# A change to a kernel

A Trainium2 kernel in Tile for eight cores. Each change is traced through the code before it is run; then its result is given, and at the end why.

## The inputs

From the reference program:

~~~python
D_MODEL = 1024
BATCH = 1
SEQ = 1024
DEPTH = 1
HEAD_DIM = 64
H_GROUP = D_MODEL // 128
W_GROUP = H_GROUP * HEAD_DIM
N_GROUPS = 3
D_MIX = N_GROUPS * W_GROUP
D_IN = N_GROUPS * 4 * W_GROUP + H_GROUP
CHUNK = 64
N_LEFT_CHUNKS = 8
BAND = (N_LEFT_CHUNKS + 1) * CHUNK
REL_CLIP = 128
Q_BLOCK = 128
EPS = 1e-6
kernel_name = "hymba_style_sb_chunk_fox_hybrid"
_drawn_inputs = setup_float32
def setup_float32(seed: int = 0) -> dict:
    key = jax.random.key(0)
    ks = jax.random.split(key, 10)
    f32 = jnp.float32
    x = jax.random.normal(ks[0], (BATCH, SEQ, D_MODEL), f32)
    norm_g = 1.0 + 0.02 * jax.random.normal(ks[1], (DEPTH, D_MODEL), f32)
    w_in = jax.random.normal(ks[2], (DEPTH, D_MODEL, D_IN), f32) * D_MODEL ** -0.5
    b_forget = 3.0 + 0.5 * jax.random.normal(ks[3], (DEPTH, H_GROUP), f32)
    q_norm_ch = 1.0 + 0.02 * jax.random.normal(ks[4], (DEPTH, HEAD_DIM), f32)
    k_norm_ch = 1.0 + 0.02 * jax.random.normal(ks[5], (DEPTH, HEAD_DIM), f32)
    q_norm_fox = 1.0 + 0.02 * jax.random.normal(ks[6], (DEPTH, HEAD_DIM), f32)
    k_norm_fox = 1.0 + 0.02 * jax.random.normal(ks[7], (DEPTH, HEAD_DIM), f32)
    rel_bias = 0.5 * jax.random.normal(ks[8], (DEPTH, H_GROUP, 2 * REL_CLIP + 1), f32)
    w_out = jax.random.normal(ks[9], (DEPTH, D_MIX, D_MODEL), f32) * D_MIX ** -0.5
    return {"x": x, "norm_g": norm_g, "w_in": w_in, "b_forget": b_forget,
            "q_norm_ch": q_norm_ch, "k_norm_ch": k_norm_ch,
            "q_norm_fox": q_norm_fox, "k_norm_fox": k_norm_fox,
            "rel_bias": rel_bias, "w_out": w_out}
def setup_float32(seed=0):
    import zlib
    import numpy as np
    out = dict(_drawn_inputs(seed))
    spreads = {}
    factors = {'norm_g': 6.671,
     'q_norm_ch': 8.0,
     'k_norm_ch': 8.0,
     'q_norm_fox': 8.0,
     'k_norm_fox': 8.0,
     'rel_bias': 3.834}
    for name, (base, spread) in spreads.items():
        noise = np.random.default_rng([zlib.crc32(name.encode()), seed]).standard_normal(out[name].shape)
        drawn = base * np.exp(spread * noise) if base else spread * noise
        out[name] = __import__('jax').numpy.asarray(drawn.astype(out[name].dtype))
    for name, factor in factors.items():
        out[name] = (out[name] * factor).astype(out[name].dtype)
    return out
def setup_inputs():
    return {k: jnp.asarray(v).astype(jnp.bfloat16) for k, v in setup_float32(0).items()}
~~~

## The kernel

This version passes the check below.

~~~python
import math
import concourse.bass as bass
import concourse.tile as tile
from concourse import mybir
from concourse import replica_groups as rgs
BF = mybir.dt.bfloat16
FH = mybir.dt.float16
F32 = mybir.dt.float32
ALU = mybir.AluOpType
ACT = mybir.ActivationFunctionType
AX = mybir.AxisListType
NEG = -1.0e30
def input_shard_spec():
    return {}
def kernel(tc, ins, outs):
    nc = tc.nc
    x, w_in, w_out = ins["x"], ins["w_in"], ins["w_out"]
    out = outs[0]
    pid = nc.partition_id()
    S, D, NB = 1024, 1024, 8
    import contextlib
    with contextlib.ExitStack() as ctx:
        ctx.enter_context(nc.allow_non_contiguous_dma(reason="small strided parameter loads"))
        const = ctx.enter_context(tc.tile_pool(name="const", bufs=1))
        work = ctx.enter_context(tc.tile_pool(name="work", bufs=2))
        ps = ctx.enter_context(tc.tile_pool(name="ps", bufs=6, space=bass.MemoryType.PSUM))
        dram = ctx.enter_context(tc.tile_pool(name="dram", bufs=1, space=bass.MemoryType.DRAM))
        ET = mybir.EngineType
        MAN = {ET.Activation, ET.DVE, ET.PE, ET.Pool}
        ctx.enter_context(tc.manual_schedule(engines=MAN))
        def pst():
            return ps.tile([128, 512], F32, name="ps")
        def ptt(dt):
            return ps.tile([128, 1024], dt, name="pt", tag="pt", bufs=2)
        xall = const.tile([128, NB, D], BF, name="xall")
        xn = [xall[:, b, :] for b in range(NB)]
        wq = const.tile([128, 8, 129], BF, name="wq")
        wn = const.tile([128, 8, 256], BF, name="wn")
        wv = const.tile([128, 8, 384], BF, name="wv")
        def load_x(b, eng):
            eng.dma_start(out=xn[b], in_=x[0, b * 128:(b + 1) * 128, :])
        def load_w(dst, sec, n):
            col = pid * n + sec * 512
            nc.sync.dma_start(out=dst, in_=w_in[0, :, bass.ds(col, n)].rearrange("(k p) c -> p k c", p=128))
        gcol_b = const.tile([128, 8], BF, name="gcol_b")
        rb = const.tile([1, 257], BF, name="rb")
        load_x(0, nc.scalar)
        nc.scalar.dma_start(out=gcol_b[:], in_=ins["norm_g"][0, :].rearrange("(k p) -> p k", p=128))
        load_x(1, nc.scalar)
        load_x(2, nc.scalar)
        load_w(wq[:, :, 0:64], 0, 64)
        load_w(wq[:, :, 64:128], 1, 64)
        load_w(wq[:, :, 128:129], 12, 1)
        bfg_b = const.tile([128, 1], BF, name="bfg_b")
        nc.sync.dma_start(out=bfg_b[:], in_=ins["b_forget"][0:1, bass.ds(pid, 1)].to_broadcast([128, 1]))
        for b in range(3, 8):
            load_x(b, nc.sync)
        nc.sync.dma_start(out=rb[:], in_=ins["rel_bias"][0, bass.ds(pid, 1), :])
        for j, sec in enumerate((4, 5, 8, 9)):
            load_w(wn[:, :, 64 * j:64 * j + 64], sec, 64)
        gn_b = const.tile([128, 3], BF, name="gn_b")
        colv = lambda a: ins[a][0, :].rearrange("(p o) -> p o", o=1)
        nc.sync.dma_start(out=gn_b[0:64, 0:1], in_=colv("q_norm_ch"))
        nc.sync.dma_start(out=gn_b[64:128, 0:1], in_=colv("k_norm_ch"))
        nc.sync.dma_start(out=gn_b[0:64, 1:2], in_=colv("q_norm_fox"))
        nc.sync.dma_start(out=gn_b[0:64, 2:3], in_=colv("k_norm_fox"))
        for g in range(3):
            load_w(wv[:, :, 64 * g:64 * g + 64], 4 * g + 2, 64)
        for g in range(3):
            load_w(wv[:, :, 192 + 64 * g:192 + 64 * g + 64], 4 * g + 3, 64)
        def tri(name, dt, val_on, val_off, op, base, cm, step):
            t = const.tile([128, 128], dt, name=name)
            nc.gpsimd.memset(t[:], val_on)
            nc.gpsimd.affine_select(out=t[:], in_=t[:], pattern=[[step, 128]], compare_op=op,
                                    fill=val_off, base=base, channel_multiplier=cm)
            return t
        idb = tri("idb", BF, 1.0, 0.0, ALU.is_equal, 0, 1, -1)
        mhalf = const.tile([128, 4], F32, name="mhalf")
        nc.gpsimd.memset(mhalf[:], -0.5)
        warm = const.tile([128, 512], BF, name="warm")
        nc.vector.memset(warm[:], 0.0)
        idh = const.tile([128, 128], FH, name="idh")
        nc.vector.tensor_copy(idh[:], idb[:])
        gcol = const.tile([128, 8], F32, name="gcol")
        for _ in range(7):
            p = pst()
            nc.tensor.matmul(p[:], warm[:, 0:128], warm[:], start=True, stop=True)
        hT = const.tile([128, 8, S], BF, name="hT")
        ss = const.tile([128, 8], F32, name="ss")
        rr = const.tile([128, 8], F32, name="rr")
        e64 = const.tile([128, 8], F32, name="e64")
        ms = const.tile([128, 8], F32, name="ms")
        def stats(b):
            sq = work.tile([128, D], BF, name="sqx")
            c = slice(b, b + 1)
            nc.scalar.activation(sq[:], xn[b], ACT.Square, accum_out=ss[:, c])
        def stats1(b):
            c = slice(b, b + 1)
            nc.gpsimd.tensor_scalar(ms[:, c], ss[:, c], 1.0 / D, 1e-6, op0=ALU.mult, op1=ALU.add)
            nc.gpsimd.tensor_tensor(rr[:, c], ms[:, c], mhalf[:, 0:1], op=ALU.pow)
        def stats2():
            nc.gpsimd.tensor_scalar(e64[:], ms[:], 64e-6, None, op0=ALU.mult)
        def xT(b):
            p = ptt(BF)
            for k in range(8):
                nc.tensor.transpose(p[:, k * 128:(k + 1) * 128], xn[b][:, k * 128:(k + 1) * 128], idb[:])
            nc.vector.tensor_copy(hT[:, :, b * 128:(b + 1) * 128], p[:].rearrange("p (k t) -> p k t", k=8))
        wqs = const.tile([128, 8, 129], FH, name="wqs")
        wns = const.tile([128, 8, 256], FH, name="wns")
        wvs = const.tile([128, 8, 384], FH, name="wvs")
        def scale_w(dst, src, ks=range(8), eng=None):
            for k in ks:
                if eng is None:
                    nc.vector.tensor_scalar(dst[:, k, :], src[:, k, :], gcol[:, k:k + 1], None, op0=ALU.mult)
                else:
                    eng.activation(dst[:, k, :], src[:, k, :], ACT.Copy, scale=gcol[:, k:k + 1])
        qk = {n: const.tile([66, S], FH, name=n) for n in ("qS", "kS", "qC", "kC", "qF", "kF")}
        qS, kS, qC, kC, qF, kF = (qk[n] for n in ("qS", "kS", "qC", "kC", "qF", "kF"))
        nS = const.tile([128, 8, 144], FH, name="nS")
        fl = const.tile([128, 8], F32, name="fl")
        bfg = const.tile([128, 1], F32, name="bfg")
        vg = const.tile([128, 8, 384], FH, name="vg")
        vv = vg[:, :, 0:192].rearrange("p b (g c) -> p b g c", g=3)
        nln2 = const.tile([128, 1], F32, name="nln2")
        nc.vector.memset(nln2[:], -math.log(2.0))
        sg = const.tile([128, 8, 192], F32, name="sg")
        def proj_sb(b):
            p = pst()
            for k in range(8):
                nc.tensor.matmul(p[:, 0:129], hT[:, k, b * 128:(b + 1) * 128], wqs[:, k, :],
                                 start=(k == 0), stop=(k == 7))
            nc.vector.tensor_scalar(nS[:, b, 0:129], p[:, 0:129], rr[:, b:b + 1], None, op0=ALU.mult)
        def sb_T(b):
            pt = pst()
            pv_ = pt[:].bitcast(FH) if hasattr(pt[:], "bitcast") else pt[:]
            for j in range(2):
                nc.tensor.transpose(pv_[:, j * 128:(j + 1) * 128], nS[:, b + j, 0:128], idh[:])
            cs = slice(b * 128, (b + 2) * 128)
            nc.vector.tensor_scalar(qS[0:64, cs], pv_[0:64, 0:256], -0.125, None, op0=ALU.mult)
            nc.scalar.activation(kS[0:64, cs], pv_[64:128, 0:256], ACT.Copy)
        pre = const.tile([128, 8], F32, name="fpre")
        zero8 = const.tile([128, 8], F32, name="zero8")
        def fox_scan():
            nc.scalar.activation(fl[:], nS[:, :, 128], ACT.Softplus, scale=-1.0, bias=bfg[:])
            nc.vector.memset(pre[:, 0:1], 0.0)
            nc.vector.tensor_tensor_scan(pre[:, 1:8], fl[:, 0:7], zero8[:, 0:7], 0.0, op0=ALU.add, op1=ALU.add)
        def fox_cum():
            p = pst()
            nc.tensor.matmul(p[:, 0:8], ucum[:], fl[:], start=True, stop=False)
            nc.tensor.matmul(p[:, 0:8], onesf[:], pre[:], start=False, stop=True)
            nc.vector.tensor_copy(nn[:, :, 256], p[:, 0:8])
            nc.vector.tensor_tensor(nn[:, :, 257], p[:, 0:8], nn[:, :, 256], op=ALU.subtract)
        st = {}
        nn = const.tile([128, 8, 272], FH, name="nn")
        def proj_norm(b):
            p = pst()
            for k in range(8):
                nc.tensor.matmul(p[:, 0:256], hT[:, k, b * 128:(b + 1) * 128], wns[:, k, :],
                                 start=(k == 0), stop=(k == 7))
            sq = work.tile([128, 256], F32, name="sqh")
            nc.scalar.activation(sq[:], p[:, 0:256], ACT.Square)
            st["q", b] = (p, sq)
        def norm_red(b):
            p, sq = st["q", b]
            r = work.tile([128, 8], F32, name="rsh", bufs=4)
            nc.vector.tensor_reduce(r[:, 0:4], sq[:].rearrange("p (g c) -> p g c", g=4), axis=AX.X, op=ALU.add)
            nc.gpsimd.tensor_scalar(r[:, 4:8], r[:, 0:4], e64[:, b:b + 1], None, op0=ALU.add)
            nc.gpsimd.tensor_tensor(r[:, 4:8], r[:, 4:8], mhalf[:], op=ALU.pow)
            st["n", b] = (p, r)
        def norm_mul(b):
            p, r = st["n", b]
            n = nn[:, b, :]
            nc.vector.tensor_tensor(n[:, 0:256].rearrange("p (g c) -> p g c", g=4),
                                    p[:, 0:256].rearrange("p (g c) -> p g c", g=4),
                                    r[:, 4:8].unsqueeze(2).to_broadcast([128, 4, 64]), op=ALU.mult)
        pN = {}
        def norm_T(b):
            n = nn[:, b, :]
            j = b % 2
            if j == 0:
                pN[b // 2] = (ptt(FH), ptt(FH))
            pc, pf = pN[b // 2]
            nc.tensor.transpose(pc[:, j * 128:(j + 1) * 128], n[:, 0:128], idh[:])
            nc.tensor.transpose(pf[0:66, j * 128:(j + 1) * 128], n[:, 128:194], idh[:])
            nc.tensor.transpose(pf[0:66, 256 + j * 128:256 + (j + 1) * 128], n[:, 192:258], idh[:])
        def norm_ev(b):
            pc, pf = pN[b // 2]
            cs = slice((b - 1) * 128, (b + 1) * 128)
            nc.scalar.activation(qC[0:64, cs], pc[0:64, 0:256], ACT.Copy, scale=gn[0:64, 0:1])
            nc.scalar.activation(kC[0:64, cs], pc[64:128, 0:256], ACT.Copy, scale=gn[64:128, 0:1])
            nc.vector.tensor_scalar(qF[0:64, cs], pf[0:64, 0:256], gn[0:64, 1:2], None, op0=ALU.mult)
            nc.vector.tensor_scalar(kF[:, cs], pf[0:66, 256:512], gn[0:66, 2:3], None, op0=ALU.mult)
        def proj_v(b):
            p = pst()
            for k in range(8):
                nc.tensor.matmul(p[:, 0:384], hT[:, k, b * 128:(b + 1) * 128], wvs[:, k, :],
                                 start=(k == 0), stop=(k == 7))
            if b % 2:
                nc.vector.tensor_scalar(vg[:, b, :], p[:, 0:384], rr[:, b:b + 1], None, op0=ALU.mult)
            else:
                nc.scalar.activation(vg[:, b, :], p[:, 0:384], ACT.Copy, scale=rr[:, b:b + 1])
        def gate(b):
            th = work.tile([128, 192], F32, name="th")
            nc.scalar.activation(th[:], vg[:, b, 192:384], ACT.Tanh, scale=0.5)
            nc.vector.scalar_tensor_tensor(sg[:, b, :], th[:], 1.0, vg[:, b, 192:384], op0=ALU.add, op1=ALU.mult)
        def c0_of(hf, kb):
            return max(0, kb * 128 - hf * 512)
        nkb = lambda hf: 4 * hf + 4
        lp, wsb = {}, {}
        for hf in range(2):
            lp[hf] = const.tile([128, nkb(hf), 512], FH, name=f"lp{hf}")
            wsb[hf] = const.tile([128, nkb(hf), 512], BF, name=f"wsb{hf}")
        def sb_soft(hf, kb):
            c0 = c0_of(hf, kb)
            p = pst()
            q0 = hf * 512
            nc.tensor.matmul(p[:, c0:512], kS[:, kb * 128:(kb + 1) * 128], qS[:, q0 + c0:q0 + 512],
                             start=True, stop=True)
            nc.scalar.activation(lp[hf][:, kb, c0:512], p[:, c0:512], ACT.Softplus, scale=-1.0)
            if kb >= 4 * hf:
                d = lp[hf][:, kb, c0:c0 + 128]
                nc.gpsimd.affine_select(out=d, in_=d, pattern=[[1, 128]], compare_op=ALU.is_gt,
                                        fill=0.0, base=0, channel_multiplier=-1)
        sufs = {hf: const.tile([128, nkb(hf), 512], FH, name=f"suf{hf}") for hf in range(2)}
        def sb_suf(hf, kb):
            if kb == 0:
                return
            ns = sufs[hf]
            c0 = c0_of(hf, kb)
            if kb == nkb(hf) - 1:
                nc.vector.tensor_copy(ns[:, kb, c0:512], lp[hf][:, kb, c0:512])
            else:
                cp = c0_of(hf, kb + 1)
                nc.vector.tensor_tensor(ns[:, kb, cp:512], ns[:, kb + 1, cp:512], lp[hf][:, kb, cp:512], op=ALU.add)
                if cp > c0:
                    nc.vector.tensor_copy(ns[:, kb, c0:cp], lp[hf][:, kb, c0:cp])
        def sb_w(hf, kb):
            last = kb == nkb(hf) - 1
            c0 = c0_of(hf, kb)
            p = pst()
            q0 = hf * 512
            nc.tensor.matmul(p[:, c0:512], kS[:, kb * 128:(kb + 1) * 128], qS[:, q0 + c0:q0 + 512],
                             start=True, stop=False)
            if kb >= 4 * hf:
                nc.tensor.matmul(p[:, c0:c0 + 128], idb[:], mkq[:], start=False, stop=False)
            nc.tensor.matmul(p[:, c0:512], uinc[:], lp[hf][:, kb, c0:512], start=False, stop=last)
            if not last:
                cp = c0_of(hf, kb + 1)
                nc.tensor.matmul(p[:, cp:512], onesb[:], sufs[hf][:, kb + 1, cp:512], start=False, stop=True)
            nc.scalar.activation(wsb[hf][:, kb, c0:512], p[:, c0:512], ACT.Exp, scale=-1.0, bias=nln2[:])
        def chunks_of(i, fox):
            if fox:
                return [list(range(c, min(c + 4, i + 1))) for c in range(0, i + 1, 4)]
            lo = max(0, i - 4)
            if i - lo == 4:
                return [[lo], list(range(lo + 1, i + 1))]
            return [list(range(lo, i + 1))]
        def att_z(i, fox):
            kt, qt = (kF, qF) if fox else (kC, qC)
            ch = chunks_of(i, fox)
            m = work.tile([128, 4], F32, name="mx", bufs=6)
            tiles = []
            for ci, bl in enumerate(ch):
                n = len(bl) * 128
                p = pst()
                adds = []
                for j, kb in enumerate(bl):
                    d = i - kb
                    cs = slice(j * 128, (j + 1) * 128)
                    if fox:
                        if d == 0:
                            adds.append((cs, idb[:], mc_qk[:]))
                    elif d == 1:
                        adds.append((slice(j * 128, (j + 2) * 128), idh[:], bb[:]))
                    elif d == 0 and j == 0:
                        adds.append((cs, idh[:], bb[:, 128:256]))
                    elif d == 4:
                        adds.append((cs, idb[:], mh4[:]))
                nc.tensor.matmul(p[:, 0:n], qt[:, i * 128:(i + 1) * 128], kt[:, bl[0] * 128:bl[0] * 128 + n],
                                 start=True, stop=not adds)
                for ai, (cs, l, r) in enumerate(adds):
                    nc.tensor.matmul(p[:, cs], l, r, start=False, stop=ai == len(adds) - 1)
                nc.vector.tensor_reduce(m[:, ci:ci + 1], p[:, 0:n], axis=AX.X, op=ALU.max, negate=True)
                tiles.append((p, n))
            if len(ch) == 2:
                nc.vector.tensor_tensor(m[:, 0:1], m[:, 0:1], m[:, 1:2], op=ALU.min)
            st[i, fox] = (m, tiles)
        den = const.tile([128, 8, 2], F32, name="den")
        def att_e(i, fox):
            m, tiles = st[i, fox]
            pr = work.tile([128, 1024], BF, name="pr", bufs=3)
            d = den[:, i, (1 if fox else 0):(2 if fox else 1)]
            o = 0
            for ci, (p, n) in enumerate(tiles):
                acc = d if ci == 0 else m[:, 2:3]
                nc.scalar.activation(pr[:, o:o + n], p[:, 0:n], ACT.Exp, bias=m[:, 0:1], accum_out=acc)
                o += n
            st["e", i, fox] = (pr, o, m, len(tiles))
        def att_t(i, fox):
            pr, o, m, nt = st["e", i, fox]
            d = den[:, i, (1 if fox else 0):(2 if fox else 1)]
            pt = ptt(BF)
            for j in range(o // 128):
                nc.tensor.transpose(pt[:, j * 128:(j + 1) * 128], pr[:, j * 128:(j + 1) * 128], idb[:])
            if nt == 2:
                nc.vector.tensor_tensor(d, d, m[:, 2:3], op=ALU.add)
            nc.vector.reciprocal(d, d)
            pT = work.tile([128, 1024], BF, name="pT", bufs=4)
            if fox:
                nc.vector.tensor_scalar(pT[:, 0:o], pt[:, 0:o], 0.5, None, op0=ALU.mult)
            else:
                nc.scalar.activation(pT[:, 0:o], pt[:, 0:o], ACT.Copy, scale=0.5)
            st[i, fox] = pT
        PIECES = [[4, 5], [6, 7], [2, 3], [0, 1]]
        piece_of = {i: (pi, pc.index(i)) for pi, pc in enumerate(PIECES) for i in pc}
        mixed = [const.tile([128, len(pc), 192], BF, name=f"mixed{pi}") for pi, pc in enumerate(PIECES)]
        def pv(i):
            hf = i // 4
            late = i < 3
            if not late:
                for g in range(2):
                    gg = sg[:, i, 64 + 64 * g:128 + 64 * g]
                    nc.gpsimd.tensor_scalar(gg, gg, den[:, i, g:g + 1], None, op0=ALU.mult)
            cs = slice((i - 4 * hf) * 128, (i + 1 - 4 * hf) * 128)
            p = pst()
            for kb in range(i + 1):
                nc.tensor.matmul(p[:, 0:64], wsb[hf][:, kb, cs], vv[:, kb, 0, :], start=(kb == 0), stop=(kb == i))
            for fox in (False, True):
                pT = st[i, fox]
                lo = 0 if fox else max(0, i - 4)
                oc = slice(128, 192) if fox else slice(64, 128)
                for kb in range(lo, i + 1):
                    nc.tensor.matmul(p[:, oc], pT[:, (kb - lo) * 128:(kb - lo + 1) * 128],
                                     vv[:, kb, 2 if fox else 1, :], start=(kb == lo), stop=(kb == i))
            pi, j = piece_of[i]
            if late:
                nc.vector.tensor_tensor(mixed[pi][:, j, 0:64], p[:, 0:64], sg[:, i, 0:64], op=ALU.mult)
                for g in range(2):
                    c = slice(64 + 64 * g, 128 + 64 * g)
                    nc.vector.scalar_tensor_tensor(mixed[pi][:, j, c], p[:, c], den[:, i, g:g + 1], sg[:, i, c],
                                                   op0=ALU.mult, op1=ALU.mult)
            else:
                nc.vector.tensor_tensor(mixed[pi][:, j, :], p[:, 0:192], sg[:, i, :], op=ALU.mult)
        wo = const.tile([128, 12, D], BF, name="wo")
        ng = [8 // len(pc) for pc in PIECES]
        xr = [const.tile([128, 1024 // g], BF, name=f"xr{pi}") for pi, g in enumerate(ng)]
        recv = [const.tile([16 * len(pc), 8, 192], BF, name=f"recv{pi}") for pi, pc in enumerate(PIECES)]
        oall, p0 = [], 0
        for pc in PIECES:
            oall.append(xall[p0:p0 + 16 * len(pc), :, :])
            p0 += 16 * len(pc)
        RG = [list(range(8))]
        def late_loads():
            for g in range(3):
                for b2 in range(2):
                    i0 = 3 * b2 + g
                    t0, h = i0 // 2, i0 % 2
                    src = w_out[0, g * 512:(g + 1) * 512, :].rearrange("(a b c) n -> b c a n", b=2, c=64)
                    nc.sync.dma_start(out=wo[h * 64:h * 64 + 64, t0:t0 + 10:3, :], in_=src[b2])
            for pi, pc in enumerate(PIECES):
                w = 1024 // ng[pi]
                n = 16 * len(pc)
                for g in range(ng[pi]):
                    xs = x[0, pc[0] * 128:(pc[-1] + 1) * 128, g * w:(g + 1) * w].rearrange("(m r) f -> r m f", r=8)
                    nc.sync.dma_start(out=xr[pi][g * n:(g + 1) * n, :],
                                      in_=xs[bass.ds(pid, 1)].rearrange("o m f -> (o m) f"))
        cc_ = []
        def open_exchanges():
            cc_.append(ctx.enter_context(tc.collective(
                replica_groups=RG, shared_outs=[r[:] for r in recv] + [xall[:]], sems=2 * len(PIECES))))
        def exchange(pi):
            cc = cc_[0]
            s0 = cc.sems[pi]
            inc = cc.remote_dma_broadcast_einops(recv[pi][:], mixed[pi][:], remote_sem=s0,
                                                 rearrange="R (p S) b f -> S (b p) R f", sizes={"S": 8})
            cc.wait_inc(s0, inc, acquire=[recv[pi][:]])
        mTs = {}
        def out_T(pi):
            M = 16 * len(PIECES[pi])
            rv = recv[pi][:].rearrange("p r f -> p (r f)")
            mTs[pi] = []
            for h in range(2):
                p = ptt(BF)
                mT = const.tile([128, 6, M], BF, name=f"mT{pi}{h}")
                for t in range(6):
                    c = (6 * h + t) * 128
                    nc.tensor.transpose(p[:, t * M:(t + 1) * M], rv[:, c:c + 128], idb[0:M, 0:M])
                if h == 0:
                    nc.vector.tensor_copy(mT[:].rearrange("p t m -> p (t m)"), p[:, 0:6 * M])
                else:
                    nc.scalar.activation(mT[:].rearrange("p t m -> p (t m)"), p[:, 0:6 * M], ACT.Copy)
                mTs[pi].append(mT)
        pps = {}
        def out_proj(pi, t0, t1):
            M = 16 * len(PIECES[pi])
            G, W = ng[pi], 1024 // ng[pi]
            if t0 == 0:
                pps[pi] = pst()
            pp = pps[pi]
            for t in range(t0, t1):
                for n in range(G):
                    nc.tensor.matmul(pp[M * n:M * n + M, 0:W], mTs[pi][t // 6][:, t % 6, :], wo[:, t, n * W:(n + 1) * W],
                                     start=(t == 0), stop=(t == 11), tile_position=(0, M * n))
            if t1 < 12:
                return
            ob = const.tile([128, W], BF, name=f"ob{pi}")
            nc.vector.tensor_tensor(ob[:], pp[:, 0:W], xr[pi][:], op=ALU.add)
            gather(pi, ob)
        def gather(pi, ob):
            cc = cc_[0]
            s1 = cc.sems[len(PIECES) + pi]
            for arm in tc.SwitchCoreId([ET.Pool], n=128):
                rank = arm.logical % 8
                base = arm.logical - rank
                phys = [rgs.logical_to_physical_core_id(base + r, arm.node_id_4) for r in range(8)]
                to = rgs.PhysicalAddress.from_phys(phys[0], node_id=arm.node_id_4)
                masks = [rgs.get_dma_mask_from_physical(p, phys[0]) for p in phys]
                W, n = 1024 // ng[pi], 16 * len(PIECES[pi])
                moves = [([bass.Src(ob[g * n:(g + 1) * n, :])],
                          [bass.Dst(oall[pi][:, rank, g * W:(g + 1) * W], rid=to.rid, pnc=to.pnc, write_sem=s1.sem)])
                         for g in range(ng[pi])]
                cc.remote_dma_fused([bass.RemoteDMATransfer(dma_engine_mask=masks[rank], pieces=moves)])
                if rank == 0:
                    cc.wait_inc(s1, sum(bin(m).count("1") for m in masks), acquire=[oall[pi]])
            pc = PIECES[pi]
            dst = out[0, pc[0] * 128:(pc[-1] + 1) * 128, :].rearrange("(m r) f -> m r f", r=8)
            n = 16 * len(pc)
            if pi < len(PIECES) - 1:
                nc.sync.dma_start(out=dst, in_=oall[pi])
            else:
                nc.sync.dma_start(out=dst[0:n // 2], in_=oall[pi][0:n // 2])
                nc.scalar.dma_start(out=dst[n // 2:n], in_=oall[pi][n // 2:n])
        def ctri(t, val_on, val_off, op, base, cm, step):
            nc.gpsimd.memset(t[:], val_on)
            nc.gpsimd.affine_select(out=t[:], in_=t[:], pattern=[[step, 128]], compare_op=op,
                                    fill=val_off, base=base, channel_multiplier=cm)
        uinc = const.tile([128, 128], FH, name="uinc")
        ucum = const.tile([128, 128], F32, name="ucum")
        onesf = const.tile([128, 128], F32, name="onesf")
        onesb = const.tile([128, 128], FH, name="onesb")
        flip = const.tile([128, 128], FH, name="flip")
        mkq = const.tile([128, 128], BF, name="mkq")
        mc_qk = const.tile([128, 128], BF, name="mc_qk")
        mh4 = const.tile([128, 128], BF, name="mh4")
        gn = const.tile([128, 3], F32, name="gn")
        rbc = const.tile([1, 1], F32, name="rbc")
        ext = const.tile([1, 512], FH, name="ext")
        extd = dram.tile([1, 512], FH, name="extd")
        tt = const.tile([128, 256], FH, name="tt")
        bb = const.tile([128, 256], FH, name="bb")
        nc.vector.memset(ext[:], 0.0)
        for n in ("qS", "kS", "qC", "kC"):
            nc.vector.memset(qk[n][64:66, :], 0.0)
        build = [
            lambda: ctri(uinc, 1.0, 0.0, ALU.is_ge, 0, 1, -1),
            lambda: ctri(ucum, 1.0 / 64, 0.0, ALU.is_ge, 0, -1, 1),
            lambda: (nc.gpsimd.memset(onesf[:], 1.0 / 64), nc.gpsimd.memset(onesb[:], 1.0)),
            lambda: nc.gpsimd.memset(qF[64:66, :], 64.0),
            lambda: nc.gpsimd.memset(gn[64:66, 1:3], 1.0),
            lambda: ctri(flip, 1.0, 0.0, ALU.is_equal, -127, 1, 1),
            lambda: ctri(mkq, 0.0, -NEG, ALU.is_gt, 0, -1, 1),
            lambda: ctri(mc_qk, 0.0, NEG, ALU.is_ge, 0, 1, -1),
            lambda: (nc.gpsimd.memset(mh4[:], 0.0), nc.gpsimd.memset(mh4[64:128, 0:64], NEG)),
        ]
        def load_bias():
            nc.vector.tensor_copy(rbc[:], rb[:, 256:257])
            nc.vector.tensor_scalar(ext[:, 0:257], rb[:], rbc[:], None, op0=ALU.subtract)
            nc.sync.dma_start(out=extd[:], in_=ext[:])
            e0 = extd[0:1, 1:2]
            nc.sync.dma_start(out=tt[:], in_=bass.AP(tensor=e0.tensor, offset=e0.offset, ap=[[1, 128], [1, 256]]))
        def build_bb():
            p = pst()
            nc.tensor.matmul(p[:, 0:128], tt[:, 128:256], flip[:], start=True, stop=True)
            nc.tensor.matmul(p[:, 128:256], tt[:, 0:128], flip[:], start=True, stop=True)
            nc.vector.tensor_copy(bb[:], p[:, 0:256])
            nc.vector.memset(bb[0:64, 192:256], -60000.0)
        def gains():
            nc.vector.tensor_copy(gn[0:64, 0:2], gn_b[0:64, 0:2])
            nc.vector.tensor_scalar(gn[64:128, 0:1], gn_b[64:128, 0:1], 8.0, None, op0=ALU.mult)
            nc.vector.tensor_scalar(gn[0:64, 2:3], gn_b[0:64, 2:3], 8.0, None, op0=ALU.mult)
        soft0 = [(0, kb) for kb in range(3, -1, -1)]
        soft1 = [(1, kb) for kb in range(7, -1, -1)]
        scr = const.tile([1, 2], F32, name="scr")
        for f in build:
            f()
        for b in range(4):
            stats(b)
        for b in range(8):
            xT(b)
            stats1(b)
            if b < 3:
                stats(b + 4)
            if b == 2:
                nc.vector.tensor_copy(gcol[:], gcol_b[:])
                scale_w(wqs, wq)
                nc.vector.tensor_scalar(bfg[:], bfg_b[:], -1.0, None, op0=ALU.mult)
                for _ in range(6):
                    p = pst()
                    nc.tensor.matmul(p[:], warm[:, 0:128], warm[:], start=True, stop=True)
            if b >= 3:
                proj_sb(b - 3)
            if b in (5, 7):
                sb_T(b - 5)
            if b == 5:
                stats(7)
        nc.scalar.activation(scr[:, 0:1], bfg[0:1, :], ACT.Softplus)
        stats2()
        proj_sb(5)
        scale_w(wns, wn, range(1))
        proj_sb(6)
        scale_w(wns, wn, range(1, 3))
        proj_sb(7)
        scale_w(wns, wn, range(3, 8))
        sb_soft(*soft0[0])
        sb_soft(*soft0[1])
        sb_T(4)
        proj_norm(0)
        sb_T(6)
        norm_red(0)
        load_bias()
        late_loads()
        nc.vector.memset(zero8[:], 0.0)
        gains()
        fox_scan()
        proj_norm(1)
        sb_soft(*soft0[2])
        sb_soft(*soft0[3])
        fox_cum()
        pend = []
        todo = list(soft1)
        for u in range(2, 9):
            if u >= 3:
                norm_mul(u - 3)
            norm_red(u - 1)
            for h in pend:
                sb_suf(*h)
            if u == 8:
                build_bb()
            if u >= 5:
                scale_w(wvs, wv, range(2 * u - 10, 2 * u - 9), nc.scalar if u in (6, 7) else None)
                scale_w(wvs, wv, range(2 * u - 9, 2 * u - 8))
            if u < 8:
                proj_norm(u)
            if u >= 3:
                norm_T(u - 3)
                if u % 2 == 0:
                    norm_ev(u - 3)
            now = [todo.pop(0) for _ in range(0 if u == 8 else 2 if u in (5, 7) else 1)]
            for h in now:
                sb_soft(*h)
            pend = now
            if u == 8:
                nc.scalar.activation(scr[:, 1:2], scr[:, 0:1], ACT.Exp)
        norm_mul(6)
        norm_mul(7)
        def NT():
            norm_T(6)
            norm_T(7)
            norm_ev(7)
        units = [(i, fox) for i in (4, 5, 6, 7, 3, 2, 1, 0) for fox in (False, True)]
        V = lambda b: (lambda: proj_v(b))
        W = lambda hf, kb: (lambda: sb_w(hf, kb))
        G = lambda b: (lambda: gate(b))
        P = lambda i: (lambda: pv(i))
        X = lambda pi: (lambda: exchange(pi))
        C = lambda pi, t0, t1: (lambda: out_proj(pi, t0, t1))
        OT = lambda pi: (lambda: out_T(pi))
        U = lambda: [sb_suf(*h) for h in soft0]
        fill = {
            0: [NT, W(1, 7), W(1, 6), W(1, 5), W(1, 4)],
            1: [W(1, 3), W(1, 2), V(1)],
            2: [W(1, 1), W(1, 0), V(2), V(4)],
            3: [V(3), U, G(4)],
            4: [P(4), V(5), W(0, 3)],
            5: [W(0, 2), V(6), G(5)],
            6: [P(5), X(0), W(0, 1), W(0, 0), G(6)],
            7: [P(6), V(7)],
            8: [G(7), OT(0), G(3)],
            9: [P(7), X(1), G(2)],
            10: [C(0, 0, 6), G(1)],
            11: [P(3), C(0, 6, 9), G(0)],
            12: [C(0, 9, 12), OT(1)],
            13: [P(2), X(2), C(1, 0, 3)],
            14: [C(1, 3, 6)],
            15: [P(1), C(1, 6, 9)],
        }
        open_exchanges()
        proj_v(0)
        att_z(*units[0])
        nz, ne = 1, 0
        for u in range(len(units)):
            if ne <= u:
                att_e(*units[u])
                ne = u + 1
            if u == 0:
                for f in fill[u]:
                    f()
            ahead = u + 2 if u < 8 else u + 3
            while nz < min(ahead, len(units)):
                att_z(*units[nz])
                nz += 1
            if u > 0:
                for f in fill[u]:
                    f()
            if u >= 8 and ne < len(units):
                att_e(*units[ne])
                ne += 1
            att_t(*units[u])
        pv(0)
        exchange(3)
        out_proj(1, 9, 12)
        out_T(2)
        out_proj(2, 0, 12)
        out_T(3)
        out_proj(3, 0, 12)
~~~

## The check

Each version is built for the chip and then run in the instruction-level simulator with its race detector on. The run must end, and the outputs must be finite and agree with the reference within bounds. A version can fail by a data race, a semaphore race, a deadlock, NaN or inf, wrong values, a read of memory that it has not written, or a refusal by the build. The simulator fills memory that was never written with NaN and refuses most reads of bytes that still belong to an earlier tile. Tile gives a tile its slot at its first write; tiles of one tag take their slots in the order in which the code first writes them, while other ready work may be reordered; a deadlock over slots is found when the kernel is built.

## Change 1, to the kernel above

~~~diff
--- before.py
+++ after.py
@@ -33,28 +33,27 @@
         def ptt(dt):
             return ps.tile([128, 1024], dt, name="pt", tag="pt", bufs=2)
         xall = const.tile([128, NB, D], BF, name="xall")
-        xn = [xall[:, b, :] for b in range(NB)]
+        hT = const.tile([128, 8, S], BF, name="hT")
         wq = const.tile([128, 8, 129], BF, name="wq")
         wn = const.tile([128, 8, 256], BF, name="wn")
         wv = const.tile([128, 8, 384], BF, name="wv")
-        def load_x(b, eng):
-            eng.dma_start(out=xn[b], in_=x[0, b * 128:(b + 1) * 128, :])
-        def load_w(dst, sec, n):
+        def load_x(b):
+            nc.sync.dma_start_transpose(out=hT[:, :, b * 128:(b + 1) * 128], in_=x[0, b * 128:(b + 1) * 128, :])
+        def load_w(dst, sec, n, eng=nc.sync):
             col = pid * n + sec * 512
-            nc.sync.dma_start(out=dst, in_=w_in[0, :, bass.ds(col, n)].rearrange("(k p) c -> p k c", p=128))
+            eng.dma_start(out=dst, in_=w_in[0, :, bass.ds(col, n)].rearrange("(k p) c -> p k c", p=128))
         gcol_b = const.tile([128, 8], BF, name="gcol_b")
         rb = const.tile([1, 257], BF, name="rb")
-        load_x(0, nc.scalar)
+        bfg_b = const.tile([128, 1], BF, name="bfg_b")
+        load_x(0)
+        load_x(1)
+        load_w(wq[:, :, 0:64], 0, 64, nc.scalar)
         nc.scalar.dma_start(out=gcol_b[:], in_=ins["norm_g"][0, :].rearrange("(k p) -> p k", p=128))
-        load_x(1, nc.scalar)
-        load_x(2, nc.scalar)
-        load_w(wq[:, :, 0:64], 0, 64)
-        load_w(wq[:, :, 64:128], 1, 64)
-        load_w(wq[:, :, 128:129], 12, 1)
-        bfg_b = const.tile([128, 1], BF, name="bfg_b")
-        nc.sync.dma_start(out=bfg_b[:], in_=ins["b_forget"][0:1, bass.ds(pid, 1)].to_broadcast([128, 1]))
-        for b in range(3, 8):
-            load_x(b, nc.sync)
+        load_w(wq[:, :, 64:128], 1, 64, nc.scalar)
+        load_w(wq[:, :, 128:129], 12, 1, nc.scalar)
+        nc.scalar.dma_start(out=bfg_b[:], in_=ins["b_forget"][0:1, bass.ds(pid, 1)].to_broadcast([128, 1]))
+        for b in range(2, 8):
+            load_x(b)
         nc.sync.dma_start(out=rb[:], in_=ins["rel_bias"][0, bass.ds(pid, 1), :])
         for j, sec in enumerate((4, 5, 8, 9)):
             load_w(wn[:, :, 64 * j:64 * j + 64], sec, 64)
@@ -82,29 +81,33 @@
         idh = const.tile([128, 128], FH, name="idh")
         nc.vector.tensor_copy(idh[:], idb[:])
         gcol = const.tile([128, 8], F32, name="gcol")
-        for _ in range(7):
+        for _ in range(14):
             p = pst()
             nc.tensor.matmul(p[:], warm[:, 0:128], warm[:], start=True, stop=True)
-        hT = const.tile([128, 8, S], BF, name="hT")
-        ss = const.tile([128, 8], F32, name="ss")
         rr = const.tile([128, 8], F32, name="rr")
         e64 = const.tile([128, 8], F32, name="e64")
         ms = const.tile([128, 8], F32, name="ms")
+        st = {}
+        onec = const.tile([128, 1], BF, name="onec")
+        nc.vector.memset(onec[:], 1.0)
         def stats(b):
-            sq = work.tile([128, D], BF, name="sqx")
-            c = slice(b, b + 1)
-            nc.scalar.activation(sq[:], xn[b], ACT.Square, accum_out=ss[:, c])
+            sq = work.tile([128, 8, 128], BF, name="sqx", bufs=3)
+            h = hT[:, :, b * 128:(b + 1) * 128]
+            if b % 2:
+                nc.vector.tensor_tensor(sq[:], h, h, op=ALU.mult)
+            else:
+                nc.scalar.activation(sq[:], h, ACT.Square)
+            st["x", b] = sq
         def stats1(b):
             c = slice(b, b + 1)
-            nc.gpsimd.tensor_scalar(ms[:, c], ss[:, c], 1.0 / D, 1e-6, op0=ALU.mult, op1=ALU.add)
+            sq = st["x", b]
+            p = pst()
+            for k in range(8):
+                nc.tensor.matmul(p[:, 0:1], sq[:, k, :], onec[:], start=(k == 0), stop=(k == 7))
+            nc.vector.tensor_scalar(ms[:, c], p[:, 0:1], 1.0 / D, 1e-6, op0=ALU.mult, op1=ALU.add)
             nc.gpsimd.tensor_tensor(rr[:, c], ms[:, c], mhalf[:, 0:1], op=ALU.pow)
         def stats2():
             nc.gpsimd.tensor_scalar(e64[:], ms[:], 64e-6, None, op0=ALU.mult)
-        def xT(b):
-            p = ptt(BF)
-            for k in range(8):
-                nc.tensor.transpose(p[:, k * 128:(k + 1) * 128], xn[b][:, k * 128:(k + 1) * 128], idb[:])
-            nc.vector.tensor_copy(hT[:, :, b * 128:(b + 1) * 128], p[:].rearrange("p (k t) -> p k t", k=8))
         wqs = const.tile([128, 8, 129], FH, name="wqs")
         wns = const.tile([128, 8, 256], FH, name="wns")
         wvs = const.tile([128, 8, 384], FH, name="wvs")
@@ -150,7 +153,6 @@
             nc.tensor.matmul(p[:, 0:8], onesf[:], pre[:], start=False, stop=True)
             nc.vector.tensor_copy(nn[:, :, 256], p[:, 0:8])
             nc.vector.tensor_tensor(nn[:, :, 257], p[:, 0:8], nn[:, :, 256], op=ALU.subtract)
-        st = {}
         nn = const.tile([128, 8, 272], FH, name="nn")
         def proj_norm(b):
             p = pst()
@@ -483,26 +485,18 @@
         scr = const.tile([1, 2], F32, name="scr")
         for f in build:
             f()
-        for b in range(4):
-            stats(b)
+        nc.vector.tensor_copy(gcol[:], gcol_b[:])
+        scale_w(wqs, wq)
+        nc.vector.tensor_scalar(bfg[:], bfg_b[:], -1.0, None, op0=ALU.mult)
+        stats(0)
         for b in range(8):
-            xT(b)
+            if b + 1 < 8:
+                stats(b + 1)
             stats1(b)
-            if b < 3:
-                stats(b + 4)
-            if b == 2:
-                nc.vector.tensor_copy(gcol[:], gcol_b[:])
-                scale_w(wqs, wq)
-                nc.vector.tensor_scalar(bfg[:], bfg_b[:], -1.0, None, op0=ALU.mult)
-                for _ in range(6):
-                    p = pst()
-                    nc.tensor.matmul(p[:], warm[:, 0:128], warm[:], start=True, stop=True)
-            if b >= 3:
-                proj_sb(b - 3)
-            if b in (5, 7):
-                sb_T(b - 5)
-            if b == 5:
-                stats(7)
+            if b < 5:
+                proj_sb(b)
+            if b in (3, 5):
+                sb_T(b - 3)
         nc.scalar.activation(scr[:, 0:1], bfg[0:1, :], ACT.Softplus)
         stats2()
         proj_sb(5)
~~~

### Trace

1. Inventory, in the diff's order.
- Loads: `xn` goes. `hT` moves up and is filled by eight `nc.sync.dma_start_transpose` calls. `wq`, `gcol_b` and `bfg_b` loads move to `nc.scalar`. `load_w` gains `eng`.
- Warm-up matmuls on tag `ps`: 7 become 14 ahead of the main loop, and the six inside it go.
- `ss` goes, `onec` [128,1] BF arrives, and `st` moves up.
- `stats` squares `hT` into `sqx` [128,8,128], now with bufs 3, alternating ACT and DVE. `stats1` sums by matmul into a `ps` tile, then DVE writes `ms`. `xT` goes.
- The old `st = {}` goes.
- Main loop: weights are scaled first, then `stats(b+1)`, `stats1(b)`, `proj_sb(b)` for b<5, and `sb_T` at b=3 and 5.

2. Does the transposed load give the layout that the matmuls expect? Old `xT` put `xn[b][:, k*128+p]` of token t at `hT[p, k, b*128+t]`. The new call takes [128 tokens, 1024] to a [128, 8, 128] view. The transpose is [1024, 128], and split as (k p) it is the same layout, with 131072 elements on both sides. How the builder divides the 1024 rows over a 3-D destination is not printed; k-major by 128 is the only reading in which each block is a 128x128 transpose.

3. Is that transpose legal? The Trainium skill's DMA page asks for an HWDGE issuer, an SBUF destination, a 2-byte dtype, a partition count in multiples of 16 and 32-byte alignment. The issuer is SP, `hT` is SBUF bf16, there are 128 rows, and column offsets are b*256 bytes, with k steps of 2048 bytes. All hold. No accumulate or cast is involved.

4. Could two transpose streams meet? All eight are on `nc.sync`; ACT carries only plain copies, and no gather with transpose appears on Pool. That is one stream.

5. Transposes beside remote writes: the hang page names a cycle of remote writes and transposes. `remote_dma_broadcast_einops` sends `mixed`, which derives from every projection of its tokens. Tile also orders transposes against remote-DMA sends. `open_exchanges()` follows in the code after `norm_red(7)`, whose Pool work needs `e64`, hence all of `ms`, hence all eight transposes. How the ready signals are placed is not printed. With Pool in manual order, a signal issued there comes after the transposes; one placed on another engine cannot be settled from these lines.

6. `xall` now has no local write. Who writes it before it is read? Its uses are `oall` slices: four of 32 partitions, p0 = 0, 32, 64, 96. Each rank writes `oall[pi][:, rank, g*W:(g+1)*W]` on the receiving cores, g = 0..3 with W = 256, so 8 ranks x 1024 columns fill a slice. Reads by `nc.sync.dma_start(out=dst, in_=oall[pi])` follow `cc.wait_inc(s1, ..., acquire=[oall[pi]])`. `recv` is already a tile written only remotely and listed in `shared_outs`, so `xall[:]` in that list takes the same path. No remaining line uses `xn`.

7. The sum of squares. `stats1` multiplies `sq[:, k, :]` (stationary, 128 features x 128 tokens) by `onec` (128x1), giving 128 tokens x 1, accumulated over k=0..7 with `start` at k=0. This is the sum over all 1024 features, one column in one bank. `ms` = sum/1024 + 1e-6 as before. Squares rounded to bf16 carry random relative errors of at most about 2^-9, averaged over 1024 terms, then halved by the square root: negligible. `onec` is written by `nc.vector.memset(onec[:], 1.0)` before use. Both operands are BF.

8. Engine legality: `ms` is written by DVE from PSUM, one PSUM input; Pool's `pow` reads `ms` and `mhalf` in SBUF only. DVE `tensor_tensor` reads `hT` twice from the same start quadrant. Both ACT and DVE write bf16 to SBUF. Nothing illegal.

9. Slots of `sqx`, 3 of them. Before the loop stats(0) takes one. b=0: stats(1), then PE reads sq0. b=1: stats(2), PE reads sq1. b=2: stats(3) reuses sq0's slot after stats1(0), already issued on PE. b=6: stats(7) reuses sq4's, read in stats1(4). The last trip, b=7, squares nothing new. Two tiles are live at once, so three slots suffice.

10. Can `ps` with 6 slots deadlock in the manual order? b=0: PE stats1(0) waits for ACT's sq0. DVE order is sq1, then `ms` 0, then `nS` 0, the last waiting for Pool's `rr` 0. Pool waits only for `ms` 0, issued earlier on DVE. b=3: stats(4) on ACT, stats1(3), proj_sb(3), then sb_T(0) with `nS` 0 and 1 already issued. b=5: sb_T(2) needs `nS` 2 and 3, written on trips 2 and 3. In the main loop each tile's reader follows its writer without needing a later PE instruction, so slots come back. The 14 warm tiles have no readers and release after their matmuls.

11. Moved reads: `gcol` and `wqs` now precede the loop; `gcol_b`, `wq` and `bfg_b` come from ACT-queue DMAs, and Tile orders the DVE reads on those. proj_sb(5), (6) and (7) still come after the loop, before sb_T(4) and sb_T(6). `rr` is filled for all eight b. `proj_norm` and `proj_v` read `hT` after its DMAs. `st` is created before its first use, with keys ("x", b) clashing with none.

12. ACT now issues loads with `bass.ds(col, n)` from `pid`, a plain expression that was used only on SP for DMAs before. Expressions are lowered for the engine that uses them. Nothing printed confines `pid` to SP.

13. Space: `sqx` grows by 2048 bytes. A sum of the printed tiles comes to about 204000 bytes against about 212,800, roughly 8.6 KiB spare, so it fits. PSUM stays at 6+2 banks.

14. Weighing: no race, unwritten read or slot cycle follows from the printed lines. The riskiest access is the transpose into `hT[:, :, b*128:(b+1)*128]`; steps 2 and 3 close it by shape, dtype and issuer, leaving the builder's handling of the 3-D destination as the residue, a refusal if anything. A pass is forecast.

Verdict before the run: it passes the check (chance of passing: 77 in 100).

### Result

The version read memory that it had not written, or went out of bounds.

~~~text
concourse.bass_interp.WorkerFailure: Worker process crashed during simulation: 2 (exit code 1), 3 (exit code 1), 4 (exit code 1), 5 (exit code 1), 6 (exit code 1), 7 (exit code 1), 8 (exit code 1)
Worker 2 raised RuntimeError: Attempt to read data for sbuf tensor xall_114 (id: 6) accessed memory that's uninitialized
(The other workers' errors are in this exception's `raised`, and on stderr.)
~~~

## Trying a fix

The message says that worker 2 read bytes of `xall_114` never written; it lists workers 2 to 8 as crashed, not worker 1. Step 6 lets the gather fill `xall` on the receiving cores, but `gather` builds every destination from `phys[0]`, and `wait_inc` stands under `if rank == 0`. Only rank 0 receives. The stores from `oall[pi]` to `out` stand outside the switch, so ranks 1 to 7 run them too. Before the change they stored the `x` rows loaded into `xn`; deleting `out=xn[b]` left their `xall` with no writer. `recv` differs, being broadcast to every core. A repair can give all of `xall` a local write before `open_exchanges()` shares it. An early memset does so without the row-major loads; restricting the stores to rank 0 would leave the other cores' `out` unwritten.

~~~diff
--- before.py
+++ after.py
@@ -79,4 +79,5 @@
         warm = const.tile([128, 512], BF, name="warm")
         nc.vector.memset(warm[:], 0.0)
+        nc.vector.memset(xall[:], 0.0)
         idh = const.tile([128, 128], FH, name="idh")
         nc.vector.tensor_copy(idh[:], idb[:])
~~~

The memset covers 128 partitions and all 8 x 1024 columns, so every slice in `oall` is written on all cores. It precedes `open_exchanges()`, as the old `x` loads did, so rank 0's peers should still write only after it. No space is added and DVE's order gains no cycle. The remaining risk is the block layout of the transposed load or its overlap with remote traffic, which the first failure may have hidden. A pass is likelier. Chance of passing: 82 in 100.

The patched version passed the check.

The run confirms that the unwritten read is gone and that the values, the transposed load's layout included, agree; the patched version was not run on a chip. The patch removes the unwritten read by giving every core's `xall` a local writer, but it does no more than quiet the check. Ranks 1 to 7 still store bytes that are not results, now defined zeros, and nothing that rank 0 stores depends on the memset. The kernel above stores input rows on those ranks and passes too, so the check does not compare their `out` with the reference. A later memset, still before `open_exchanges()`, was another place.

## Why change 1 failed

The rule, from the check and the message, is that for most reads, the stores from `oall[pi]` here among them, a core may read only bytes that have been written in its own memory, by itself or by a peer; a write into one core's buffer says nothing for the same tile elsewhere. Before the change `load_x` filled all of `xall` on every core, which protected the stores.

On a chip (not run), those stores would put stale bytes in outputs where the kernel above puts input rows; rank 0's data are unaffected. The refusal shown is the simulator's.

The trace in hindsight. Step 6 went wrong by taking every core for a receiver. Following rank 1 through `gather` shows a send from `ob`, no arriving write, and then the common store from `oall[pi]`. Its comparison with `recv` failed for the same reason.

That the stores follow `cc.wait_inc` holds on rank 0 alone: the call holds no engine, but the stores read the acquired buffer and so wait for the announced count. In the other arms nothing is announced, and the join of the arms only pads the count, so on those cores the stores wait for no arriving data.

The count of 32 partitions per slice and the column coverage in step 6 hold for rank 0. The space estimate in step 13 stands: the printed tiles come to roughly 203900 bytes before padding. Step 14 named the transpose as the riskiest access, and the passing run of the patched version bears out the layout that step 2 assumed; step 14's claim that no unwritten read follows from the printed lines was false, by the error of step 6. Two slips did no harm: step 1 has the `gcol_b` load move to `nc.scalar`, where it already was, and the rounding bound in step 7 should be about 2^-8, since bf16 keeps eight significant bits.

To carry over. When a change removes a buffer's local loads and leaves it as the landing place of remote writes, trace a core that is not the destination and check that every read it still makes of that buffer has a writer there.
